# Two-layer trunk of gated recurrence, sparse attention and gated output projections

A Trainium2 kernel in Tile, and a series of changes to it. Each change is traced through the code, then its result is given.

The kernel runs two layers over 256 tokens of width 1024, with the residual stream `h` kept in SBUF and the columns of `w_in` loaded chunk by chunk on `nc.sync`. Each weight chunk of `w_in`, `w_out` and `w_pg`, and each activation that it multiplies, is split into a high and a low float32r part, and each of these projections adds three matmul products into a PSUM tile of tag "mm". Each layer computes compressed attention and two causal softmax branches into `oN`, a gated recurrence built up level by level through masks in `AT` into `oG`, the gates that form `y`, and then the `w_out` and `w_pg` projections that update `h`. PE does the matmuls and transposes, VectorE, ScalarE and GpSimd do the elementwise work, and tiles come from pools with a fixed number of slots per tag. The framework records who writes and who reads each tile and emits the waits between engines and queues; a slot is reused only after the readers of its earlier tile.

## The inputs

The reference program's inputs, by name, type and shape:

~~~text
x: float32 [1, 256, 1024]
p: float32 [2, 1, 256, 256]
norm_g: float32 [2, 1024]
w_in: float32 [2, 1024, 4376]
hgrn_lb: float32 [2, 512]
hgrn_onorm_g: float32 [2, 128]
nsa_qnorm_g: float32 [2, 64]
nsa_knorm_g: float32 [2, 3, 64]
cmp_pe: float32 [2, 2, 32, 64]
cmp_w1: float32 [2, 2, 2048, 128]
cmp_w2: float32 [2, 2, 128, 64]
w_out: float32 [2, 1024, 1024]
ple_norm_g: float32 [2, 1024]
w_pg: float32 [2, 1024, 1024]
w_pp: float32 [2, 256, 1024]
~~~

## The kernel

This version passes the check below.

~~~python
from contextlib import ExitStack
import numpy as np
import concourse.bass as bass
import concourse.tile as tile
from concourse import mybir
from concourse._compat import with_exitstack
F32 = mybir.dt.float32
F32R = mybir.dt.float32r
BF = mybir.dt.bfloat16
U8 = mybir.dt.uint8
AF = mybir.ActivationFunctionType
OP = mybir.AluOpType
AX = mybir.AxisListType
T, D, L = 256, 1024, 2
NK = D // 128
EPS = 1e-6
PAIRS = [(0, 4), (1, 5), (2, 6), (3, 7)]
HORD = [h for p in PAIRS for h in p]
LEV = [1, 2, 4, 8, 16, 32, 64]
SM_NG, SM_PG, SM_OG, SM_QG, SM_QR, SM_KC, SM_KR, SM_GQ, SM_GK, SM_PE, SM_N = \
    0, 8, 16, 17, 18, 19, 20, 22, 38, 70, 102
CN_ID, CN_CA, CN_CN, CN_CM, CN_RO, CN_VM, CN_BD, CN_KM, CN_N = \
    0, 128, 256, 496, 736, 768, 776, 904, 934
def in_groups():
    c = {}
    o = 0
    for n, w in (("hq", 512), ("hf", 512), ("hi", 512), ("hgo", 512), ("hz", 512), ("nq", 512),
                 ("kcm", 128), ("vcm", 128), ("ksl", 128), ("vsl", 128), ("kwn", 128),
                 ("vwn", 128), ("ng", 24), ("nz", 512)):
        c[n] = np.arange(o, o + w)
        o += w
    perm = np.concatenate([np.arange(h * 64, h * 64 + 64) for h in HORD])
    c["nq"] = c["nq"][perm]
    c["nz"] = c["nz"][perm]
    c["ng"] = c["ng"].reshape(3, 8)[:, HORD].reshape(-1)
    ch = []
    def two(n):
        ch.append((n + "0", c[n][:256]))
        ch.append((n + "1", c[n][256:]))
    two("hf")
    ch.append(("cm", np.concatenate([c["kcm"], c["vcm"]])))
    two("nq")
    ch.append(("kk", np.concatenate([c["ksl"], c["kwn"], c["ng"]])))
    ch.append(("vv", np.concatenate([c["vsl"], c["vwn"]])))
    two("hq")
    two("hi")
    two("nz")
    two("hz")
    two("hgo")
    return ch
CHUNKS = in_groups()
@with_exitstack
def trunk(ctx: ExitStack, tc: tile.TileContext, d):
    nc = tc.nc
    PE, V, S, G = nc.tensor, nc.vector, nc.scalar, nc.gpsimd
    cst = ctx.enter_context(tc.tile_pool(name="cst", bufs=1))
    wr = ctx.enter_context(tc.tile_pool(name="wr", bufs=3))
    wsp = ctx.enter_context(tc.tile_pool(name="wsp", bufs=2))
    act = ctx.enter_context(tc.tile_pool(name="act", bufs=1))
    tmp = ctx.enter_context(tc.tile_pool(name="tmp", bufs=2))
    ps = ctx.enter_context(tc.tile_pool(name="ps", bufs=1, space=bass.MemoryType.PSUM))
    def mmt(name="mm"):
        return ps.tile([128, 512], F32, name=name, tag="mm", bufs=3)
    def axt(name="ax"):
        return ps.tile([128, 512], F32, name=name, tag="ax", bufs=4)
    h = act.tile([128, NK, T], F32, name="h")
    for i in range(2):
        nc.sync.dma_start(out=h[:, 4 * i:4 * i + 4], in_=d["xT"][:, 4 * i:4 * i + 4])
    sm = []
    for l in range(L):
        s = cst.tile([128, SM_N], F32, name=f"sm{l}")
        sm.append(s)
    nc.sync.dma_start(out=sm[0], in_=d["sm"][0])
    cn = cst.tile([128, CN_N], F32, name="cn")
    hm = cst.tile([128, 8, 128], U8, name="hm")
    lbt = cst.tile([128, L, 4], F32, name="lbt")
    ones = cst.tile([128, 1], F32, name="ones")
    V.memset(ones, 1.0)
    mhalf = cst.tile([128, 16], F32, name="mhalf")
    V.memset(mhalf, -0.5)
    idf = cn[:, CN_ID:CN_ID + 128]
    idb = cst.tile([128, 128], BF, name="idb")
    cab = cst.tile([128, 128], BF, name="cab")
    cnb = cst.tile([128, 240], BF, name="cnb")
    lbv = cst.tile([128, 2, 4], F32, name="lbv")
    def late_consts():
        nc.sync.dma_start(out=cn, in_=d["cn"])
        hmf = wr.tile([128, 8, 128], F32, name="hmf", tag="raw")
        nc.sync.dma_start(out=hmf, in_=d["hm"])
        V.tensor_copy(hm, hmf)
        nc.sync.dma_start(out=lbt, in_=d["lb"])
        nc.sync.dma_start(out=sm[1], in_=d["sm"][1])
        V.tensor_copy(idb, idf)
        V.tensor_copy(cab, cn[:, CN_CA:CN_CA + 128])
        V.tensor_copy(cnb, cn[:, CN_CN:CN_CN + 240])
    AT = [cst.tile([128, 4, 128], F32, name=f"at{i}") for i in range(2)]
    for a in AT:
        G.memset(a, 0.0)
    nload = [0]
    def load(src, n, k=NK):
        raw = wr.tile([128, k * n], F32, name="raw", tag="raw")
        nc.sync.dma_start(out=raw, in_=src)
        return raw.rearrange("p (k n) -> p k n", k=k)
    def split(raw, n, k=NK):
        hi = wsp.tile([128, k, n], F32R, name="hi", tag="hi")
        lo = wsp.tile([128, k, n], F32R, name="lo", tag="lo")
        for a in range(0, k, 4):
            b = min(a + 4, k)
            i = nload[0]
            nload[0] += 1
            if i % 2 == 0:
                G.tensor_scalar(hi[:, a:b], raw[:, a:b], 1.0, 1.0, op0=OP.mult, op1=OP.mult)
            else:
                S.activation(hi[:, a:b], raw[:, a:b], AF.Copy)
            V.tensor_tensor(lo[:, a:b], raw[:, a:b], hi[:, a:b].bitcast(F32), op=OP.subtract)
        return hi, lo
    def xsplit(name):
        xh = act.tile([128, NK, T], F32R, name=name + "h", tag="xh", bufs=2)
        xl = act.tile([128, NK, T], F32R, name=name + "l", tag="xl", bufs=2)
        return xh, xl
    def scaled_split(x, src, g, k):
        S.activation(x[0][:, k], src, AF.Copy, scale=g)
        V.scalar_tensor_tensor(x[1][:, k], src, g, x[0][:, k].bitcast(F32), op0=OP.mult,
                               op1=OP.subtract)
    def proj_b(w, x, n=256):
        p = mmt()
        for j in range(n // 128):
            o = p[:, j * 256:(j + 1) * 256]
            c = slice(j * 128, (j + 1) * 128)
            for k in range(NK):
                PE.matmul(o, lhsT=w[0][:, k, c], rhs=x[0][:, k], start=k == 0, stop=False)
                PE.matmul(o, lhsT=w[0][:, k, c], rhs=x[1][:, k], start=False, stop=False)
                PE.matmul(o, lhsT=w[1][:, k, c], rhs=x[0][:, k], start=False, stop=k == NK - 1)
        return p.rearrange("p (j t) -> p j t", j=2)
    def proj_a(w, x, n, out, tt):
        c = slice(tt * 128, (tt + 1) * 128)
        for k in range(NK):
            PE.matmul(out, lhsT=x[0][:, k, c], rhs=w[0][:, k], start=k == 0, stop=False)
            PE.matmul(out, lhsT=x[0][:, k, c], rhs=w[1][:, k], start=False, stop=False)
            PE.matmul(out, lhsT=x[1][:, k, c], rhs=w[0][:, k], start=False, stop=k == NK - 1)
    def sq_acc(acc, src, k):
        t = tmp.tile([128, T], F32, name="sq")
        if k == 0:
            S.activation(acc, src, AF.Square)
        else:
            S.activation(t, src, AF.Square)
            G.tensor_tensor(acc, acc, t, op=OP.add)
    def row_stats(acc):
        p = axt("st")
        for tt in range(2):
            PE.matmul(p[:, tt:tt + 1], lhsT=acc[:, tt * 128:(tt + 1) * 128], rhs=ones,
                      start=True, stop=True)
        ve = tmp.tile([128, 2], F32, name="ve")
        V.tensor_scalar(ve, p[:, 0:2], 1.0 / D, EPS, op0=OP.mult, op1=OP.add)
        r = tmp.tile([128, 2], F32, name="r")
        G.tensor_tensor(r, ve, mhalf[:, 0:2], op=OP.pow)
        q = axt("rb")
        for tt in range(2):
            PE.matmul(q[:, tt * 128:(tt + 1) * 128], lhsT=r[:, tt:tt + 1].to_broadcast([128, 128]),
                      rhs=idf, start=True, stop=True)
        R = tmp.tile([128, T], F32, name="R")
        S.activation(R, q[:, 0:T], AF.Copy)
        return ve, r, R
    x = xsplit("xa")
    acc = tmp.tile([128, T], F32, name="acc")
    for k in range(NK):
        scaled_split(x, h[:, k], sm[0][:, SM_NG + k:SM_NG + k + 1], k)
        sq_acc(acc, h[:, k], k)
    for l in range(L):
        sml = sm[l]
        def scol(c, n=1):
            return sml[:, c:c + n]
        off = [0]
        wch = {}
        for name, cols in CHUNKS:
            wch[name] = (off[0], len(cols))
            off[0] += len(cols) * NK
        def chunk(name):
            o, n = wch[name]
            return split(load(d["w_in"][l, :, o:o + NK * n], n), n)
        w = chunk("hf0")
        if l == 0:
            late_consts()
        ve, r, R = row_stats(acc)
        Rb = R[:, None, :].to_broadcast([128, 2, T])
        e64 = tmp.tile([128, 2], F32, name="e64")
        V.tensor_scalar(e64, ve, EPS * 64.0, None, op0=OP.mult)
        e1 = tmp.tile([128, 2], F32, name="e1")
        V.tensor_scalar(e1, ve, EPS, None, op0=OP.mult)
        rh = tmp.tile([128, 2], F32, name="rh")
        V.tensor_scalar(rh, r, 0.5, None, op0=OP.mult)
        if l > 0:
            dl = tmp.tile([128, 4], F32, name="dl")
            V.tensor_tensor(dl, lbt[:, l], lbt[:, l - 1], op=OP.subtract)
            S.activation(lbv[:, 0], dl, AF.Sigmoid)
            S.activation(lbv[:, 1], dl, AF.Sigmoid, scale=-1.0)
        FG = act.tile([128, 4, T], F32, name="FG", tag="tF")
        KG = act.tile([128, 4, T], F32, name="KG", tag="tG")
        for c in range(2):
            if c:
                w = chunk("hf1")
            p = proj_b(w, x)
            fl = tmp.tile([128, 2, T], F32, name="fl", tag="t512", bufs=3)
            V.tensor_tensor(fl, p, Rb, op=OP.mult)
            hs = slice(2 * c, 2 * c + 2)
            S.activation(FG[:, hs], fl, AF.Sigmoid)
            S.activation(KG[:, hs], fl, AF.Sigmoid, scale=-1.0)
            if l > 0:
                for hd in range(2 * c, 2 * c + 2):
                    V.tensor_scalar(FG[:, hd], FG[:, hd], lbv[:, 1, hd:hd + 1], lbv[:, 0, hd:hd + 1],
                                    op0=OP.mult, op1=OP.add)
                    V.tensor_scalar(KG[:, hd], KG[:, hd], lbv[:, 1, hd:hd + 1], None, op0=OP.mult)
        w = chunk("cm")
        w1 = [load(d["w1"][l, :, v * 2048:(v + 1) * 2048], 128, 16) for v in range(2)]
        w2 = tmp.tile([128, 2, 64], F32, name="w2")
        nc.sync.dma_start(out=w2, in_=d["w2"][l])
        p = proj_b(w, x)
        XS = act.tile([128, 2, 2, T], F32, name="XS", tag="tQ")
        for g in range(2):
            gp = slice(64 * g, 64 * g + 64)
            V.tensor_tensor(XS[0:64, :, g, :], p[gp], R[gp, None, :].to_broadcast([64, 2, T]),
                            op=OP.mult)
            V.tensor_tensor(XS[64:128, :, g, 0:T - 1], p[gp, :, 1:T],
                            R[gp, None, 1:T].to_broadcast([64, 2, T - 1]), op=OP.mult)
        BL = act.tile([128, 2, 16, 2, 15], F32, name="BL", tag="tK")
        for v in range(2):
            for g in range(2):
                src = XS[:, v, g, 0:240].rearrange("p (c j two) -> p j c two", j=8, two=2)
                src2 = XS[:, v, g, 16:256].rearrange("p (c j two) -> p j c two", j=8, two=2)
                pe = scol(SM_PE + 16 * v, 16)
                V.tensor_tensor(BL[:, v, 0:8, g, :], src[:, :, :, 0],
                                pe[:, 0:8, None].to_broadcast([128, 8, 15]), op=OP.add)
                V.tensor_tensor(BL[:, v, 8:16, g, :], src2[:, :, :, 0],
                                pe[:, 8:16, None].to_broadcast([128, 8, 15]), op=OP.add)
        ph = axt("hid")
        hid = tmp.tile([128, 2, 30], F32, name="hid")
        hvr = tmp.tile([128, 4, 30], F32, name="hvr")
        for v in range(2):
            o = ph[:, v * 32:v * 32 + 30]
            for j in range(16):
                PE.matmul(o, lhsT=w1[v][:, j], rhs=BL[:, v, j].rearrange("p g c -> p (g c)"),
                          start=j == 0, stop=j == 15)
            S.activation(hid[:, v], o, AF.Tanh, scale=0.5)
        V.scalar_tensor_tensor(hvr, hid[:, 1, None, :].to_broadcast([128, 4, 30]), 1.0,
                               ph[:, None, 32:62].to_broadcast([128, 4, 30]), op0=OP.add, op1=OP.mult)
        hk = tmp.tile([128, 2, 15], F32, name="hk")
        V.scalar_tensor_tensor(hk.rearrange("p g c -> p (g c)"), hid[:, 0], 1.0, ph[:, 0:30],
                               op0=OP.add, op1=OP.mult)
        pk = axt("kc")
        for g in range(2):
            PE.matmul(pk[64 * g:64 * g + 64, 0:15], lhsT=w2[:, 0], rhs=hk[:, g], start=True, stop=True)
        PE.matmul(pk[0:120, 64:128], lhsT=hvr.rearrange("p a b -> p (a b)"), rhs=w2[:, 1],
                  start=True, stop=True)
        VCB = act.tile([128, 8, 64], F32, name="VCB")
        V.tensor_tensor(VCB[0:120], pk[0:120, None, 64:128].to_broadcast([120, 8, 64]),
                        cn[0:120, CN_VM:CN_VM + 8, None].to_broadcast([120, 8, 64]), op=OP.mult)
        kcr = tmp.tile([128, 15], F32, name="kcr")
        S.activation(kcr, pk[:, 0:15], AF.Copy, scale=0.5)
        kcs = tmp.tile([128, 15], F32, name="kcs")
        V.tensor_tensor(kcs, kcr, kcr, op=OP.mult)
        pk2 = axt("kc2")
        PE.matmul(pk2[:, 0:15], lhsT=cn[:, CN_BD:CN_BD + 128], rhs=kcs, start=True, stop=True)
        kcv = tmp.tile([128, 15], F32, name="kcv")
        V.tensor_scalar(kcv, pk2[:, 0:15], 1.0 / 64, EPS, op0=OP.mult, op1=OP.add)
        kci = tmp.tile([128, 15], F32, name="kci")
        G.tensor_tensor(kci, kcv, mhalf[:, 0:15], op=OP.pow)
        kcn = tmp.tile([128, 15], F32, name="kcn")
        V.scalar_tensor_tensor(kcn, kcr, scol(SM_KC), kci, op0=OP.mult, op1=OP.mult)
        KCB = tmp.tile([128, 2, 15], F32, name="KCB")
        V.tensor_tensor(KCB, kcn[:, None, :].to_broadcast([128, 2, 15]),
                        cn[:, CN_KM:CN_KM + 30].rearrange("p (g c) -> p g c", g=2), op=OP.mult)
        rt = cn[:, CN_RO:CN_RO + 32].rearrange("p (t x i) -> p t x i", t=2, x=2)
        rope = {}
        for nm, c0 in (("q", SM_GQ), ("k0", SM_GK), ("k1", SM_GK + 16)):
            t = tmp.tile([128, 2, 2, 2, 8], F32, name="rp" + nm)
            for x2 in range(2):
                V.tensor_tensor(t[:, :, x2], rt[:, :, x2, None, :].to_broadcast([128, 2, 2, 8]),
                                scol(c0, 16).rearrange("p (a i) -> p a i", a=2)[:, None]
                                .to_broadcast([128, 2, 2, 8]), op=OP.mult)
            rope[nm] = t
        def do_rope(xt, tab, tt, nh):
            v = xt[:, :, 0:16].rearrange("p h (a i) -> p h a i", a=2)
            ta = tmp.tile([128, nh, 2, 8], F32, name="ra", tag="ra")
            tb = tmp.tile([128, nh, 2, 8], F32, name="rb2", tag="rb2")
            V.tensor_tensor(ta, v, tab[:, tt, 0, None].to_broadcast([128, nh, 2, 8]), op=OP.mult)
            V.tensor_tensor(tb, v, tab[:, tt, 1, None].to_broadcast([128, nh, 2, 8]), op=OP.mult)
            V.tensor_tensor(v[:, :, 0], ta[:, :, 0], tb[:, :, 1], op=OP.subtract)
            V.tensor_tensor(v[:, :, 1], ta[:, :, 1], tb[:, :, 0], op=OP.add)
        qN = act.tile([128, 4, T], F32, name="qN", tag="tq0")
        qR = act.tile([128, 4, T], F32, name="qR", tag="tq1")
        for c in range(2):
            w = chunk(f"nq{c}")
            p = mmt()
            for tt in range(2):
                proj_a(w, x, 256, p[:, tt * 256:(tt + 1) * 256], tt)
            sq = tmp.tile([128, 512], F32, name="sqq", tag="t512", bufs=3)
            S.activation(sq, p, AF.Square)
            ss = tmp.tile([128, 2, 4], F32, name="ss")
            V.tensor_reduce(ss, sq.rearrange("p (t h e) -> p t h e", t=2, h=4), axis=AX.X, op=OP.add)
            vv = tmp.tile([128, 2, 4], F32, name="vv")
            V.tensor_tensor(vv, ss, e64[:, :, None].to_broadcast([128, 2, 4]), op=OP.add)
            rq = tmp.tile([128, 8], F32, name="rq")
            G.tensor_tensor(rq, vv.rearrange("p t h -> p (t h)"), mhalf[:, 0:8], op=OP.pow)
            qn = tmp.tile([128, 8, 64], F32, name="qn", tag="t512", bufs=3)
            V.tensor_tensor(qn, p.rearrange("p (h e) -> p h e", e=64),
                            rq[:, :, None].to_broadcast([128, 8, 64]), op=OP.mult)
            for which in range(2):
                if which:
                    for tt in range(2):
                        do_rope(qn[:, 4 * tt:4 * tt + 4], rope["q"], tt, 4)
                pt = axt("qt")
                for pr in range(2):
                    for tt in range(2):
                        PE.transpose(pt[:, pr * 256 + tt * 128:pr * 256 + tt * 128 + 128],
                                     qn[:, 4 * tt + 2 * pr:4 * tt + 2 * pr + 2].rearrange("p a e -> p (a e)"),
                                     idf)
                S.activation((qR if which else qN)[:, 2 * c:2 * c + 2].rearrange("p a t -> p (a t)"), pt,
                             AF.Copy, scale=scol(SM_QR if which else SM_QG))
        w = chunk("kk")
        kT = act.tile([128, 2, T], F32, name="kT", tag="tk")
        gt = act.tile([128, 2, 3, 8], F32, name="gt")
        ptk = axt("kt")
        kps = []
        for tt in range(2):
            p = mmt()[:, 0:280]
            proj_a(w, x, 280, p, tt)
            S.activation(gt[:, tt].rearrange("p a b -> p (a b)"), p[:, 256:280], AF.Tanh,
                         scale=rh[:, tt:tt + 1])
            sq = tmp.tile([128, 256], F32, name="sqk", tag="t512", bufs=3)
            S.activation(sq, p[:, 0:256], AF.Square)
            ss = tmp.tile([128, 4], F32, name="ssk")
            V.tensor_reduce(ss, sq.rearrange("p (h e) -> p h e", h=4), axis=AX.X, op=OP.add)
            vv = tmp.tile([128, 4], F32, name="vvk")
            V.scalar_tensor_tensor(vv, ss, 1.0 / 64, e1[:, tt:tt + 1].to_broadcast([128, 4]),
                                   op0=OP.mult, op1=OP.add)
            rk = tmp.tile([128, 4], F32, name="rk")
            G.tensor_tensor(rk, vv, mhalf[:, 0:4], op=OP.pow)
            kn = tmp.tile([128, 4, 64], F32, name="kn", tag="t512", bufs=3)
            V.tensor_tensor(kn, p[:, 0:256].rearrange("p (h e) -> p h e", e=64),
                            rk[:, :, None].to_broadcast([128, 4, 64]), op=OP.mult)
            for b in range(2):
                do_rope(kn[:, 2 * b:2 * b + 2], rope[f"k{b}"], tt, 2)
                PE.transpose(ptk[:, b * 256 + tt * 128:b * 256 + tt * 128 + 128],
                             kn[:, 2 * b:2 * b + 2].rearrange("p a e -> p (a e)"), idf)
        for b in range(2):
            S.activation(kT[:, b], ptk[:, b * 256:(b + 1) * 256], AF.Copy, scale=scol(SM_KR + b))
        V.tensor_scalar(gt, gt, 0.5, 0.5, op0=OP.mult, op1=OP.add)
        w = chunk("vv")
        Vn = act.tile([128, 2, 2, 2, 64], F32, name="Vn")
        p = mmt()
        for tt in range(2):
            proj_a(w, x, 256, p[:, tt * 256:(tt + 1) * 256], tt)
        for tt in range(2):
            S.activation(Vn[:, tt].rearrange("p a b e -> p (a b e)"), p[:, tt * 256:(tt + 1) * 256],
                         AF.Copy, scale=r[:, tt:tt + 1])
        pc = axt("sc")[:, 0:240].rearrange("p (t n) -> p t n", t=2)
        for tt in range(2):
            PE.matmul(pc[:, tt], lhsT=idb, rhs=cnb[:, tt * 120:(tt + 1) * 120], start=True, stop=False)
            for pr in range(4):
                PE.matmul(pc[:, tt, pr * 30:(pr + 1) * 30], lhsT=qN[:, pr, tt * 128:(tt + 1) * 128],
                          rhs=KCB.rearrange("p g c -> p (g c)"), start=False, stop=pr == 3)
        pcv = pc.rearrange("p t (h c) -> p (t h) c", c=15)
        mx = tmp.tile([128, 16], F32, name="mx")
        V.tensor_reduce(mx, pcv, axis=AX.X, op=OP.max)
        ec = tmp.tile([128, 16, 15], F32, name="ec")
        V.tensor_tensor(ec, pcv, mx[:, :, None].to_broadcast([128, 16, 15]), op=OP.subtract)
        S.activation(ec, ec, AF.Exp)
        V.tensor_tensor(ec, ec, cn[:, CN_CM:CN_CM + 240].rearrange("p (h c) -> p h c", c=15), op=OP.mult)
        sc = tmp.tile([128, 16], F32, name="scs")
        V.tensor_reduce(sc, ec, axis=AX.X, op=OP.add)
        V.tensor_scalar(sc, sc, 1e-30, None, op0=OP.max)
        V.reciprocal(sc, sc)
        V.tensor_tensor(sc.rearrange("p (t h) -> p t h", t=2), sc.rearrange("p (t h) -> p t h", t=2),
                        gt[:, :, 0], op=OP.mult)
        V.tensor_tensor(ec, ec, sc[:, :, None].to_broadcast([128, 16, 15]), op=OP.mult)
        ptc = axt("ptc")
        for tt in range(2):
            PE.transpose(ptc[0:120, tt * 128:(tt + 1) * 128],
                         ec[:, 8 * tt:8 * tt + 8].rearrange("p h c -> p (h c)"), idf)
        PC = act.tile([128, T], F32, name="PC")
        S.activation(PC[0:120], ptc[0:120, 0:T], AF.Copy)
        oN = act.tile([128, 4, T], F32, name="oN")
        nev = 0
        for pr in range(4):
            po = ps.tile([128, 512], F32, name="po", tag="po", bufs=1)[:, 0:T]
            PE.matmul(po, lhsT=VCB[0:120, 2 * pr:2 * pr + 2].rearrange("p a e -> p (a e)"),
                      rhs=PC[0:120], start=True, stop=False, skip_group_check=True)
            for tt in range(2):
                ns = 128 * (tt + 1)
                nm = tmp.tile([128, 2, 2], F32, name="nm")
                sums = tmp.tile([128, 2, 2], F32, name="sums")
                P = tmp.tile([128, 2, 2, ns], F32, name="P", tag="P")
                banks = []
                for par in range(2):
                    sv = axt("s")[:, 0:2 * ns].rearrange("p (b s) -> p b s", b=2)
                    pp_ = slice(64 * par, 64 * par + 64)
                    PE.matmul(sv, lhsT=qR[pp_, pr, tt * 128:(tt + 1) * 128], rhs=kT[pp_, :, 0:ns],
                              start=True, stop=False)
                    PE.matmul(sv[:, :, ns - 128:ns], lhsT=idb,
                              rhs=cab[:, None, :].to_broadcast([128, 2, 128]), start=False, stop=True)
                    banks.append(sv)
                for par in range(2):
                    V.tensor_reduce(nm[:, par], banks[par], axis=AX.X, op=OP.max, negate=True)
                    for b in range(2):
                        S.activation(P[:, par, b], banks[par][:, b], AF.Exp, bias=nm[:, par, b:b + 1],
                                     accum_out=sums[:, b, par:par + 1])
                V.reciprocal(sums, sums)
                V.tensor_tensor(sums, sums, gt[:, tt, 1:3, 2 * pr:2 * pr + 2], op=OP.mult)
                for par in range(2):
                    for b in range(2):
                        G.tensor_scalar(P[:, par, b], P[:, par, b], sums[:, b, par:par + 1], 1.0,
                                        op0=OP.mult, op1=OP.mult)
                nst = tt + 1
                if tt == 0:
                    pt = axt("pt").rearrange("p (a b s t) -> p a b s t", a=2, b=2, s=1)
                PT = tmp.tile([128, 2, 2, nst, 128], F32, name="PT", tag="PT")
                for par in range(2):
                    if tt == 1:
                        pt = axt("pt").rearrange("p (a b s t) -> p a b s t", a=1, b=2, s=2)
                    for b in range(2):
                        for st in range(nst):
                            PE.transpose(pt[:, par if tt == 0 else 0, b, st],
                                         P[:, par, b, st * 128:(st + 1) * 128], idf)
                    if tt == 1:
                        if nev % 2:
                            S.activation(PT[:, par], pt[:, 0], AF.Copy)
                        else:
                            V.tensor_copy(PT[:, par], pt[:, 0])
                        nev += 1
                if tt == 0:
                    S.activation(PT, pt, AF.Copy)
                for par in range(2):
                    for b in range(2):
                        for st in range(nst):
                            PE.matmul(po[64 * par:64 * par + 64, tt * 128:(tt + 1) * 128],
                                      lhsT=Vn[:, st, b, par], rhs=PT[:, par, b, st], start=False,
                                      stop=b == 1 and st == nst - 1, skip_group_check=True)
            S.activation(oN[:, pr], po, AF.Copy)
        Q0 = act.tile([128, 4, T], F32, name="Q0", tag="tq0")
        for c in range(2):
            w = chunk(f"hq{c}")
            p = proj_b(w, x)
            V.tensor_tensor(Q0[:, 2 * c:2 * c + 2], p, Rb, op=OP.mult)
        Vg = act.tile([128, 2, 4, 128], F32, name="Vg")
        for c in range(2):
            w = chunk(f"hi{c}")
            p = mmt()
            for tt in range(2):
                proj_a(w, x, 256, p[:, tt * 256:(tt + 1) * 256], tt)
            for tt in range(2):
                S.activation(Vg[:, tt, 2 * c:2 * c + 2].rearrange("p a e -> p (a e)"),
                             p[:, tt * 256:(tt + 1) * 256], AF.Copy, scale=r[:, tt:tt + 1])
        Qb = act.tile([128, 2, 4, 128], F32, name="Qb", tag="tQ")
        Kb = act.tile([128, 2, 4, 128], F32, name="Kb", tag="tK")
        Kt = [None, None]
        Qt = [None, None]
        def level(tt, i, Kx, Qx):
            pa = axt("lv").rearrange("p (h t) -> p h t", h=4)
            for hd in range(4):
                PE.matmul(pa[:, hd], lhsT=Kx[:, hd], rhs=Qx[:, hd], start=True, stop=True)
            V.copy_predicated(AT[tt], hm[:, i, None, :].to_broadcast([128, 4, 128]), pa)
        for tt in range(2):
            ts_ = slice(tt * 128, (tt + 1) * 128)
            level(tt, 7, KG[:, :, ts_], Q0[:, :, ts_])
            Q = Qb[:, tt]
            Qt[tt] = Q
            V.tensor_tensor(Q, Q0[:, :, ts_], FG[:, :, ts_], op=OP.mult)
            K = Kb[:, tt]
            Kt[tt] = K
            S.activation(K, KG[:, :, ts_], AF.Copy)
            tot = FG[:, :, ts_]
            for i, lv in enumerate(LEV):
                level(tt, i, K, Q)
                nb = 64 // lv
                tv = tot.rearrange("p h (b two) -> p h b two", two=2)
                te, to = tv[:, :, :, 0], tv[:, :, :, 1]
                sh = [128, 4, nb, lv]
                qv = Q.rearrange("p h (b two l) -> p h b two l", two=2, l=lv)[:, :, :, 1]
                kv = K.rearrange("p h (b two l) -> p h b two l", two=2, l=lv)[:, :, :, 0]
                if lv < 64 or tt == 1:
                    V.tensor_tensor(qv, qv, te[:, :, :, None].to_broadcast(sh), op=OP.mult)
                if lv < 64 or tt == 0:
                    V.tensor_tensor(kv, kv, to[:, :, :, None].to_broadcast(sh), op=OP.mult)
                if lv < 64:
                    nt = tmp.tile([128, 4, nb], F32, name=f"tot{lv}")
                    V.tensor_tensor(nt, te, to, op=OP.mult)
                    tot = nt
        pa = axt("lx")
        for hd in range(4):
            PE.matmul(pa[:, hd * 128:(hd + 1) * 128], lhsT=Kt[0][:, hd], rhs=Qt[1][:, hd], start=True,
                      stop=True)
        A2 = act.tile([128, 4, 128], F32, name="A2")
        S.activation(A2.rearrange("p h t -> p (h t)"), pa, AF.Copy)
        oG = act.tile([128, 4, T], F32, name="oG", tag="tq1")
        pr_ = axt("os")
        for c in range(2):
            po = axt("og").rearrange("p (h t) -> p h t", h=2)
            sqo = tmp.tile([128, 2, T], F32, name="sqo", tag="t512", bufs=3)
            for j in range(2):
                hd = 2 * c + j
                PE.matmul(po[:, j, 0:128], lhsT=Vg[:, 0, hd], rhs=AT[0][:, hd], start=True, stop=True)
                PE.matmul(po[:, j, 128:256], lhsT=Vg[:, 0, hd], rhs=A2[:, hd], start=True, stop=False)
                PE.matmul(po[:, j, 128:256], lhsT=Vg[:, 1, hd], rhs=AT[1][:, hd], start=False, stop=True)
            S.activation(sqo, po, AF.Square)
            S.activation(oG[:, 2 * c:2 * c + 2], po, AF.Copy, scale=scol(SM_OG))
            for j in range(2):
                for tt in range(2):
                    i = (2 * c + j) * 2 + tt
                    PE.matmul(pr_[:, i:i + 1], lhsT=sqo[:, j, tt * 128:(tt + 1) * 128], rhs=ones,
                              start=True, stop=True)
        vo = tmp.tile([128, 8], F32, name="vo")
        V.tensor_scalar(vo, pr_[:, 0:8], 1.0 / 128, EPS, op0=OP.mult, op1=OP.add)
        ro = tmp.tile([128, 8], F32, name="ro")
        G.tensor_tensor(ro, vo, mhalf[:, 0:8], op=OP.pow)
        for c in range(2):
            pb = axt("rob")
            for i in range(4):
                PE.matmul(pb[:, i * 128:(i + 1) * 128],
                          lhsT=ro[:, 4 * c + i:4 * c + i + 1].to_broadcast([128, 128]), rhs=idf,
                          start=True, stop=True)
            V.tensor_tensor(oG[:, 2 * c:2 * c + 2].rearrange("p h t -> p (h t)"),
                            oG[:, 2 * c:2 * c + 2].rearrange("p h t -> p (h t)"), pb, op=OP.mult)
        y = xsplit("y")
        def gate_chunk(name, dst, other):
            w = chunk(name)
            p = proj_b(w, x)
            z = tmp.tile([128, 2, T], F32, name="z", tag="t512", bufs=3)
            V.tensor_tensor(z, p, Rb, op=OP.mult)
            th = tmp.tile([128, 2, T], F32, name="th", tag="th", bufs=2)
            S.activation(th, z, AF.Tanh, scale=0.5)
            V.scalar_tensor_tensor(dst, th, 1.0, z if other is None else other, op0=OP.add, op1=OP.mult)
        def y_split(yf, k0, sc_):
            ys = slice(k0, k0 + 2)
            S.activation(y[0][:, ys], yf, AF.Copy, scale=sc_)
            V.scalar_tensor_tensor(y[1][:, ys], yf, sc_, y[0][:, ys].bitcast(F32), op0=OP.mult,
                                   op1=OP.subtract)
        for c in range(2):
            gz = tmp.tile([128, 2, T], F32, name="gz", tag="gz", bufs=2)
            gate_chunk(f"nz{c}", gz, None)
            V.tensor_tensor(gz, gz, oN[:, 2 * c:2 * c + 2], op=OP.mult)
            y_split(gz, 4 + 2 * c, 0.5)
        GG = act.tile([128, 4, T], F32, name="GG")
        for c in range(2):
            gate_chunk(f"hz{c}", GG[:, 2 * c:2 * c + 2], None)
        for c in range(2):
            s_ = slice(2 * c, 2 * c + 2)
            gate_chunk(f"hgo{c}", GG[:, s_], GG[:, s_])
            V.tensor_tensor(GG[:, s_], GG[:, s_], oG[:, s_], op=OP.mult)
            y_split(GG[:, s_], 2 * c, 0.25)
        pT = act.tile([128, 2, T], F32, name="pT", tag="tk")
        nc.sync.dma_start(out=pT, in_=d["pT"][l])
        wpp = load(d["w_pp"][l], 1024, 2)
        PPt = [act.tile([128, 4, T], F32, name=f"PPt{i}", tag=t) for i, t in enumerate(("tF", "tG"))]
        for c in range(4):
            p = mmt()
            for j in range(2):
                for k in range(2):
                    PE.matmul(p[:, j * 256:(j + 1) * 256],
                              lhsT=wpp[:, k, (2 * c + j) * 128:(2 * c + j + 1) * 128], rhs=pT[:, k],
                              start=k == 0, stop=k == 1)
            S.activation(PPt[c // 2][:, 2 * (c % 2):2 * (c % 2) + 2].rearrange("p a t -> p (a t)"), p, AF.Copy, scale=0.5)
        x = xsplit("xb")
        acc = tmp.tile([128, T], F32, name="acc")
        for c in range(4):
            w = split(load(d["w_out"][l, :, c * 2048:(c + 1) * 2048], 256), 256)
            p = proj_b(w, y)
            s_ = slice(2 * c, 2 * c + 2)
            V.tensor_tensor(h[:, s_], p, h[:, s_], op=OP.add)
            for k in range(2 * c, 2 * c + 2):
                scaled_split(x, h[:, k], scol(SM_PG + k), k)
                sq_acc(acc, h[:, k], k)
        w = split(load(d["w_pg"][l, :, 0:2048], 256), 256)
        _, _, R = row_stats(acc)
        Rb = R[:, None, :].to_broadcast([128, 2, T])
        if l + 1 < L:
            xn = xsplit("xa")
            acc = tmp.tile([128, T], F32, name="acc")
        for c in range(4):
            if c:
                w = split(load(d["w_pg"][l, :, c * 2048:(c + 1) * 2048], 256), 256)
            p = proj_b(w, x)
            s_ = slice(2 * c, 2 * c + 2)
            u = tmp.tile([128, 2, T], F32, name="u", tag="t512", bufs=3)
            V.tensor_tensor(u, p, Rb, op=OP.mult)
            th = tmp.tile([128, 2, T], F32, name="thg", tag="th", bufs=2)
            S.activation(th, u, AF.Tanh, scale=0.5)
            V.scalar_tensor_tensor(th, th, 1.0, PPt[c // 2][:, 2 * (c % 2):2 * (c % 2) + 2], op0=OP.add, op1=OP.mult)
            V.tensor_tensor(h[:, s_], h[:, s_], th, op=OP.add)
            if l + 1 < L:
                for k in range(2 * c, 2 * c + 2):
                    scaled_split(xn, h[:, k], sm[l + 1][:, SM_NG + k:SM_NG + k + 1], k)
                    sq_acc(acc, h[:, k], k)
            else:
                nc.sync.dma_start(out=d["yT"][:, s_], in_=h[:, s_])
        if l + 1 < L:
            x = xn
def constants():
    cn = np.zeros((128, CN_N), np.float32)
    cn[:, CN_ID:CN_ID + 128] = np.eye(128)
    i = np.arange(128)
    cn[:, CN_CA:CN_CA + 128] = np.where(i[None, :] > i[:, None], -1e30, 0.0)
    c_end = np.arange(15) * 16 + 31
    for tt in range(2):
        ok = c_end[None, :] <= (i + 128 * tt)[:, None]
        ok = np.tile(ok, (1, 8))
        cn[:, CN_CN + tt * 120:CN_CN + (tt + 1) * 120] = np.where(ok, 0.0, -1e30)
        cn[:, CN_CM + tt * 120:CN_CM + (tt + 1) * 120] = ok
    inv = (500000.0 ** (-np.arange(0, 16, 2, dtype=np.float64) / 16)).astype(np.float32)
    ang = (np.arange(T, dtype=np.float32)[:, None] * inv[None, :]).astype(np.float64)
    ro = np.stack([np.cos(ang), np.sin(ang)], 1).reshape(2, 128, 2, 8).transpose(1, 0, 2, 3)
    cn[:, CN_RO:CN_RO + 32] = ro.reshape(128, 32)
    rows = np.arange(120)
    vm = np.zeros((120, 8), np.float32)
    vm[rows, (rows // 30) * 2 + (rows % 30) // 15] = 0.5
    cn[:120, CN_VM:CN_VM + 8] = vm
    cn[:, CN_BD:CN_BD + 128] = (i[:, None] // 64) == (i[None, :] // 64)
    cn[:, CN_KM:CN_KM + 30] = (i[:, None] // 64) == (np.arange(30)[None, :] // 15)
    hm = np.zeros((128, 8, 128), np.float32)
    s, t = i[:, None], i[None, :]
    for n, lv in enumerate(LEV):
        hm[:, n] = (s // (2 * lv) == t // (2 * lv)) & ((s // lv) % 2 == 0) & ((t // lv) % 2 == 1)
    hm[:, 7] = s == t
    return cn, hm
def kernel(x, p, norm_g, w_in, hgrn_lb, hgrn_onorm_g, nsa_qnorm_g, nsa_knorm_g, cmp_pe, cmp_w1,
           cmp_w2, w_out, ple_norm_g, w_pg, w_pp):
    import concourse.bacc as bacc
    from concourse.bass_utils import run_bass_kernel_spmd
    f = lambda a: np.asarray(a)
    c = np.ascontiguousarray
    x, p, w_in, w_out, w_pg, w_pp = map(f, (x, p, w_in, w_out, w_pg, w_pp))
    def kt(w):
        return w.reshape(w.shape[0] // 128, 128, -1).transpose(1, 0, 2)
    a = {}
    a["xT"] = c(kt(x[0].T))
    a["pT"] = c(np.stack([kt(p[l, 0].T) for l in range(L)]))
    win = []
    for l in range(L):
        k = kt(w_in[l])
        win.append(np.concatenate([k[:, :, cols].reshape(128, -1) for _, cols in CHUNKS], 1))
    a["w_in"] = c(np.stack(win))
    rperm = np.concatenate([np.arange(512)] + [512 + np.arange(hh * 64, hh * 64 + 64) for hh in HORD])
    def chunked(w):
        return np.concatenate([kt(w)[:, :, j * 256:(j + 1) * 256].reshape(128, -1) for j in range(4)], 1)
    a["w_out"] = c(np.stack([chunked(w_out[l][rperm]) for l in range(L)]))
    a["w_pg"] = c(np.stack([chunked(w_pg[l]) for l in range(L)]))
    a["w_pp"] = c(np.stack([kt(w_pp[l]).reshape(128, -1) for l in range(L)]))
    w1 = f(cmp_w1).reshape(L, 2, 16, 128, 128)
    a["w1"] = c(w1.transpose(0, 3, 1, 2, 4).reshape(L, 128, -1))
    a["w2"] = c(f(cmp_w2).transpose(0, 2, 1, 3))
    sm = np.zeros((L, 128, SM_N), x.dtype)
    for l in range(L):
        sm[l, :, SM_NG:SM_NG + 8] = f(norm_g)[l].reshape(8, 128).T
        sm[l, :, SM_PG:SM_PG + 8] = f(ple_norm_g)[l].reshape(8, 128).T
        sm[l, :, SM_OG] = f(hgrn_onorm_g)[l]
        qg, kg = f(nsa_qnorm_g)[l], f(nsa_knorm_g)[l]
        def rot(g):
            g = g.copy()
            g[:16] = 1.0
            return np.tile(g, 2)
        sm[l, :, SM_QG] = np.tile(qg, 2)
        sm[l, :, SM_QR] = rot(qg)
        sm[l, :, SM_KC] = np.tile(kg[0], 2)
        sm[l, :, SM_KR] = rot(kg[1])
        sm[l, :, SM_KR + 1] = rot(kg[2])
        sm[l, :, SM_GQ:SM_GQ + 16] = qg[None, :16]
        sm[l, :, SM_GK:SM_GK + 16] = kg[1][None, :16]
        sm[l, :, SM_GK + 16:SM_GK + 32] = kg[2][None, :16]
        pe = f(cmp_pe)[l].reshape(2, 16, 128)
        sm[l, :, SM_PE:SM_PE + 32] = pe.transpose(2, 0, 1).reshape(128, 32)
    a["sm"] = sm
    a["lb"] = c(f(hgrn_lb).reshape(L, 4, 128).transpose(2, 0, 1))
    a["cn"], a["hm"] = constants()
    nc = bacc.Bacc("TRN2", target_bir_lowering=False, num_devices=1)
    d = {k: nc.dram_tensor(k, v.shape, mybir.dt.from_np(v.dtype), kind="ExternalInput").ap()
         for k, v in a.items()}
    d["yT"] = nc.dram_tensor("yT", (128, NK, T), F32, kind="ExternalOutput").ap()
    with tile.TileContext(nc) as tc:
        trunk(tc, d)
    r = run_bass_kernel_spmd(nc, [a], core_ids=[0])
    yT = r.results[0]["yT"]
    return c(yT.transpose(1, 0, 2).reshape(D, T).T)[None]
~~~

## The check

Each version is built for the chip and then run in the instruction-level simulator with its race detector on. The run must end, and the outputs must be finite and agree with the reference within bounds. A version can fail by a data race (a PSUM bank conflict among them), a semaphore race, a deadlock, NaN or inf, wrong values, a read of memory that it has not written, or a refusal by the build. The simulator fills memory that was never written with NaN and refuses most reads of bytes that still belong to an earlier tile. Tile gives a tile its slot at its first write; tiles of one tag take their slots in the order in which the code first writes them, while other ready work may be reordered; a deadlock over slots is found when the kernel is built.

## Change 1, to the kernel above

~~~diff
--- before.py
+++ after.py
@@ -85,9 +85,7 @@
     lbv = cst.tile([128, 2, 4], F32, name="lbv")
     def late_consts():
         nc.sync.dma_start(out=cn, in_=d["cn"])
-        hmf = wr.tile([128, 8, 128], F32, name="hmf", tag="raw")
-        nc.sync.dma_start(out=hmf, in_=d["hm"])
-        V.tensor_copy(hm, hmf)
+        nc.sync.dma_start(out=hm, in_=d["hm"])
         nc.sync.dma_start(out=lbt, in_=d["lb"])
         nc.sync.dma_start(out=sm[1], in_=d["sm"][1])
         V.tensor_copy(idb, idf)
@@ -615,7 +613,7 @@
     cn[:120, CN_VM:CN_VM + 8] = vm
     cn[:, CN_BD:CN_BD + 128] = (i[:, None] // 64) == (i[None, :] // 64)
     cn[:, CN_KM:CN_KM + 30] = (i[:, None] // 64) == (np.arange(30)[None, :] // 15)
-    hm = np.zeros((128, 8, 128), np.float32)
+    hm = np.zeros((128, 8, 128), np.uint8)
     s, t = i[:, None], i[None, :]
     for n, lv in enumerate(LEV):
         hm[:, n] = (s // (2 * lv) == t // (2 * lv)) & ((s // lv) % 2 == 0) & ((t // lv) % 2 == 1)
~~~

The mask `hm` is now built on the host as uint8 and loaded straight into its U8 tile by `nc.sync.dma_start`, without the `hmf` staging tile and the `V.tensor_copy`. Two things are to be checked: whether the DRAM tensor `d["hm"]` and the tile `hm` have one dtype, so that the transfer needs no cast, and whether every `V.copy_predicated` in `level` reads `hm` after that transfer has landed.

`a["cn"], a["hm"] = constants()` hands the host array over, and each input DRAM tensor is declared with `mybir.dt.from_np(v.dtype)`. `np.zeros((128, 8, 128), np.uint8)` therefore gives a uint8 tensor, and assigning the boolean masks stores 0 or 1 in it. The tile is `cst.tile([128, 8, 128], U8, name="hm")`, the same shape and dtype. The Trainium skill's DMA page ties a cast during DMA to the GpSimd queue; here 1024 bytes per partition are copied unchanged, so `nc.sync` may carry them.

`late_consts()` is called once, at `l == 0`, and its transfer is the only writer of `hm`. The readers are the `V.copy_predicated` calls in `level`: eight masks for each of two `tt`, 16 per layer and 32 in all. Every one follows the transfer in the code, so each read carries a dependence on that write, and VectorE waits for the DMA's completion before the first.

`hm` has its own tag in a pool with `bufs=1`, so no other tile takes its bytes during either layer. The masks hold.

Verdict: it passes the check.

Result: the version passed the check.

## Change 2, to the kernel above

~~~diff
--- before.py
+++ after.py
@@ -429,9 +429,9 @@
                         nev += 1
                 if tt == 0:
                     S.activation(PT, pt, AF.Copy)
-                for par in range(2):
-                    for b in range(2):
-                        for st in range(nst):
+                for b in range(2):
+                    for st in range(nst):
+                        for par in range(2):
                             PE.matmul(po[64 * par:64 * par + 64, tt * 128:(tt + 1) * 128],
                                       lhsT=Vn[:, st, b, par], rhs=PT[:, par, b, st], start=False,
                                       stop=b == 1 and st == nst - 1, skip_group_check=True)
~~~

The loops around the matmuls that accumulate `Vn` times `PT` into `po` are reordered so that `par` runs innermost instead of outermost. Two things are to be checked: whether each `start=False` matmul adds to what its half of `po` already holds when the two halves alternate, and whether both `par` halves of `PT` are written before the matmuls that read them.

Each `po` begins with `PE.matmul(po, lhsT=VCB[0:120, ...], rhs=PC[0:120], start=True, ...)`. Its output covers 128 partitions and 256 columns, so the bank's written-bits are cleared once and then set on all those columns in all four quadrants. The later matmuls have `start=False` and write partitions 0–63 or 64–127, two whole quadrants each. By the Trainium skill's PSUM page such a matmul adds wherever the bit is set, so alternating halves never turns an addition into an overwrite.

Within one `par` the order of `b` and `st` is the same nest, so each half receives its 2 × `nst` terms in one fixed order. Every `Vn` operand spans all 128 rows, so the two halves share one row tile, differ in column tile and touch disjoint partitions.

For `tt == 0`, one `S.activation(PT, pt, AF.Copy)` writes both halves of `PT`. For `tt == 1`, the `par` loop writes `PT[:, 0]` and `PT[:, 1]` and ends before the first of these matmuls is traced. Each matmul depends on the copy that wrote its slice, so PE waits for both halves.

Verdict: it passes the check.

Result: the version passed the check.

## Change 3, on top of change 1

~~~diff
--- before.py
+++ after.py
@@ -390,7 +390,12 @@
                 P = tmp.tile([128, 2, 2, ns], F32, name="P", tag="P")
                 banks = []
                 for par in range(2):
-                    sv = axt("s")[:, 0:2 * ns].rearrange("p (b s) -> p b s", b=2)
+                    if tt == 0:
+                        if par == 0:
+                            bk = axt("s")
+                        sv = bk[:, par * 256:(par + 1) * 256].rearrange("p (b s) -> p b s", b=2)
+                    else:
+                        sv = axt("s").rearrange("p (b s) -> p b s", b=2)
                     pp_ = slice(64 * par, 64 * par + 64)
                     PE.matmul(sv, lhsT=qR[pp_, pr, tt * 128:(tt + 1) * 128], rhs=kT[pp_, :, 0:ns],
                               start=True, stop=False)
~~~

For `tt == 0` the two `par` score blocks now share one PSUM tile `bk`, at columns 0 and 256, instead of taking one `axt("s")` tile each. Two things are to be checked: whether both matmuls of the first `par` have written `bk` before the second's `start=True` clears the bank's written-bits, and whether each view in `banks` keeps its scores until `V.tensor_reduce` and `S.activation` read them.

For `tt == 0`, `ns` is 128, so each `sv` has 2 × 128 = 256 fp32 columns and `bk` fills one 512-column bank. PE gets four matmuls: scores and mask for `par` 0 on columns 0–255, then scores and mask for `par` 1 on columns 256–511. `pp_` is partitions 0–63 and then 64–127, so the two score matmuls contract over 64 rows in different row tiles of the array, while both write all 128 partitions of one bank.

The Trainium skill's PSUM page says that different row tiles of one tiling mode must not write one bank and quadrant at once, and that software has to order them. Disjoint columns do not help. Both score matmuls go to `nc.tensor`; the framework emits waits between engines and queues, no printed line puts a wait inside PE's own queue, and the mask matmul between them is one more entry there, not a wait. The first place fails: `par` 1's write is not ordered after `par` 0's.

`V.tensor_reduce` and `S.activation` come after all four matmuls, and `bk` keeps its "ax" slot until they have read. That place holds, but the bank they read was filled by two racing writes.

Verdict: it fails with a data race.

Result: the version failed with a data race.

~~~text
PsumBankConflict: PSUM bank conflict (core 0): PE WRITE(s_823) and the earlier PE WRITE(s_823) both use PSUM bank 0, partitions 0-31, and nothing orders them: the earlier instruction is PE instruction #459 and engine PE is only synchronized with PE instructions through #408. PSUM collision: two Tensor Engine matmuls from different row tiles (stationary operands at SBUF partitions 0 and 64, tiling mode 64x128) write the same PSUM bank quadrant (partitions 0-127 and 0-127) without ordering. The PE array runs different row tiles of one tiling mode concurrently; on trn2 this is NRT error 1004 (PSUM_COLLISION) at 4 or more fp32 columns per matmul and silently wrong sums at 1-2 columns. Order the two with a semaphore wait, or put them on different banks. (neuron-cc's scheduler fences such pairs, in a pass concourse does not run; Tile serializes the accesses to each PSUM bank.)
[cut]
~~~
